# A change to a kernel

A Trainium2 kernel in raw Bass. Each change is traced through the code before it is run; then its result is given, and at the end why.

## The inputs

From the reference program:

~~~python
D_MODEL = 1024
BATCH = 1
SEQ = 256
DEPTH = 2
HEAD_DIM = 64
N_SB = 6
N_DSA = 6
N_IDX = 8
IDX_DIM = 64
TOPK_MAX = 256
N_HG = 4
HG_DK = 128
HG_DV = 64
D_FF = 4 * D_MODEL
ROPE_THETA = 500000.0
ROT_DIM = HEAD_DIM // 4
Q_BLOCK = 128
HG_CHUNK = 64
EPS = 1e-6
F_MIN = 1e-12
NEG = -1e30
W_SB = N_SB * HEAD_DIM
W_DSA = N_DSA * HEAD_DIM
W_HF = N_HG * HG_DK
W_HV = N_HG * HG_DV
IDX_SCALE = (IDX_DIM * N_IDX) ** -0.5
SPLITS = (W_SB, W_SB, W_SB,
          W_DSA, HEAD_DIM, HEAD_DIM,
          N_IDX * IDX_DIM, IDX_DIM, N_IDX,
          W_HF, W_HF, W_HV, W_HV,
          D_MODEL, D_MODEL, D_MODEL)
D_IN = sum(SPLITS)
DEPTH_2 = 1
MEM_LEN = 256
GRID_W = 64
NA_HEADS = D_MODEL // (2 * HEAD_DIM)
NA_WIN_ROWS = 8
NA_WIN_COLS = 16
DIL_PAIRS = ((128, 1), (512, 4), (2048, 16))
DIL_GROUPS = len(DIL_PAIRS)
DIL_HEADS_PER_GROUP = D_MODEL // (4 * HEAD_DIM)
DIL_HEADS = DIL_GROUPS * DIL_HEADS_PER_GROUP
DIL_BLOCK = 128
MEM_HEADS = 4
T5_BUCKETS = 32
T5_MAX_DIST = 1024
def setup_inputs(seed=0):
    out = dict(first_inputs(seed))
    for name, value in second_inputs(seed + 1).items():
        if name != "x":
            out[name + "_2"] = value
    return out
def setup_inputs(seed=0):
    import zlib
    import numpy as np
    out = dict(_drawn_inputs(seed))
    spreads = {}
    factors = {'norm_mix': 3.234,
     'qn_dsa': 5.829,
     'kn_dsa': 6.961,
     'hgrn_lb': 3.562,
     'hgrn_onorm': 4.469,
     'g_mix_2': 8.0,
     'qk_gain_2': 4.251,
     't5_table_2': 4.041,
     'g_mem_2': 8.0,
     'b_r1_2': 64.0,
     'b_r2_2': 34.768,
     'na_rpb_2': 4.558,
     'g_ffn_2': 8.0}
    for name, (base, spread) in spreads.items():
        noise = np.random.default_rng([zlib.crc32(name.encode()), seed]).standard_normal(out[name].shape)
        drawn = base * np.exp(spread * noise) if base else spread * noise
        out[name] = jnp.asarray(drawn.astype(out[name].dtype))
    for name, factor in factors.items():
        out[name] = (out[name] * factor).astype(out[name].dtype)
    return out
~~~

## The kernel

This version passes the check below. Parts that the changes do not touch are left out, as marked.

~~~python
import math
from contextlib import ExitStack
import numpy as np
import concourse.bass as bass
from concourse import mybir
F32 = mybir.dt.float32
U32 = mybir.dt.uint32
ALU = mybir.AluOpType
ACT = mybir.ActivationFunctionType
AX = mybir.AxisListType
P = 128
T = 256
NT = T // P
D = 1024
KD = D // P
# ... lines 16 to 37 left out
GRID = 64
N_EXP, N_GRP, EPG = 32, 4, 8
# ... lines 40 to 43 left out
QUADS = N_EXP // 4
# ... lines 45 to 61 left out
def chunks_of_layer(l):
# ... lines 63 to 69 left out
    return [((l, key), 0 if key == "kv" else l, name, r0, 8, c0, w) for key, name, r0, c0, w in c]
def chunks_of_block2():
    c = [(("p", j), "w_in_2", 0, 512 * j, 512) for j in P_ORDER]
    c += [(("wo", j), "w_out_2", 0, 512 * j, 512) for j in range(2)]
    return [((2, key), 0, name, r0, 8, c0, w) for key, name, r0, c0, w in c]
# ... lines 75 to 151 left out
class Banks:
# ... lines 153 to 157 left out
    def give(self, key, long=False, told=True):
# ... lines 159 to 164 left out
        self.give_at(key, b, told)
    def give_at(self, key, b, told=True):
        assert key not in self.at, key
        self.at[key] = (b, self.uses[b], self.fulls[b] if told else None)
        self.uses[b] += 1
        self.fulls[b] += told
    def bank(self, key):
        return self.at[key][0]
    def full(self, key):
        b, _, f = self.at[key]
        return self.full_sem[b], f + 1
    def freed(self, key):
        b, u, _ = self.at[key]
        return self.free_sem[b], u + 1
# ... lines 179 to 181 left out
def build(nc, a, out):
    ctx = ExitStack()
    with ctx:
        ctx.enter_context(nc.allow_non_contiguous_dma(reason="parameter columns of a few KiB"))
        def sb(name, shape, dt=F32):
            return ctx.enter_context(nc.sbuf_tensor(name, shape, dt))
        def sem(name):
            return ctx.enter_context(nc.semaphore(name))
# ... lines 190 to 339 left out
        X = Cutter(region, REGION)
        ffn_squares = X.cut(NT, D)
        xg, yslot = X.cut(KD, P), X.cut(D)
        quad_hid, aTq = X.cut(512), X.cut(4, P)
        gateT = yslot[:, 512:768]
# ... lines 345 to 349 left out
        put = Cutter(region, at_put + 72 + 48 + 192, at_put).cut(T)
# ... lines 351 to 357 left out
                      hT_flat.rearrange("p (e f) -> p e f", e=2)]
        wslot += [None, own_slot[:, :, :]]
        S = Cutter(region, at_six + 4096 + P, at_six)
        aT = [S.cut(4, T) for _ in range(2)]
        gate = [S.cut(T) for _ in range(2)]
        sgm = [S.cut(T) for _ in range(2)]
        hm = [S.cut(T) for _ in range(4)]
        zeros = S.cut(P)
        overflow = sb("overflow", [1, 8], mybir.dt.int32)
        psum = [ctx.enter_context(nc.psum_tensor(f"bank{b}", [P, 512], F32)) for b in range(8)]
        NA_ROW = NA_HEADS * 15 * 31
        kv_dram = nc.dram_tensor("mem_kv_rows", [P, NT * 512], F32, kind="Internal").ap()
        na_dram = nc.dram_tensor("na_bias_rows", [GRID, NA_ROW], F32, kind="Internal").ap()
        t5_row_dram = nc.dram_tensor("t5_rows", [12, 512], F32, kind="Internal").ap()
        t5_dram = nc.dram_tensor("t5_bias_rows", [12, P, 512], F32, kind="Internal").ap()
        gate_dram = nc.dram_tensor("gate_rows", [N_EXP, T], F32, kind="Internal").ap()
        bank_full = [sem(f"bank{b}_full") for b in range(8)]
        bank_free = [sem(f"bank{b}_free") for b in range(8)]
        slot_full = [sem(f"slot{j}_full") for j in range(MSLOTS)]
        (x_late_loaded, first_half_loaded, down_chunk_used, consts_loaded, x_loaded, first_loaded, eps_set, act_step, dve_step, ss_ready, ffn_squared, ffn_summed,
         rs_ready, diag_ready, log1p_ready, exp_z_ready, sp_ready, sba_ready, head_sums, head_std, R_ready, sig_ready, f_ready,
         logf_ready, level_exponents, level_exps, level_ready, o_sums, o_std, og_ready, rel_used, rowmax_ready,
         exps_ready, probs_ready, probsT_used, gates_ready, mix_ready, hid_ready, lb_shifted, lb_exps,
# ... lines 381 to 387 stand in the diff
             "logf_ready level_exponents level_exps level_ready o_sums o_std og_ready rel_used rowmax_ready "
             "exps_ready probs_ready probsT_used gates_ready mix_ready hid_ready lb_shifted lb_exps "
             "mem_loaded kv_stored kv_loaded dense_turned dense_hT t5_loaded t5_masked t5_stored t5_copied bias_loaded seg_squared seg_sums seg_std seg_normed "
# ... lines 391 to 397 stand in the diff
        NCH = len(chunks)
        chunk_at = {c[0]: n for n, c in enumerate(chunks)}
        arrive, slot_total = [], [0] * MSLOTS
        for n, c in enumerate(chunks):
            slot_total[n % SLOTS] += 16 * {"w_br": 3, "w_down": 2}.get(c[2], 1)
            arrive.append((slot_full[n % SLOTS], slot_total[n % SLOTS]))
        exp_arrive = []
        for m in range(QUADS * QCH):
            j = EXP_SLOT[m % MSLOTS]
            slot_total[j] += 32 if j == HALVES else 16
            exp_arrive.append((slot_full[j], slot_total[j]))
        def slot(n):
            return ring[:, n % SLOTS, :, :]
        bk = Banks(bank_full, bank_free)
        last_use = [None] * NCH
        def used(chunk, key):
            last_use[chunk_at[chunk]] = bk.full(key)
        def give_turns(l, name, half):
            for j in (2 * half, 2 * half + 1):
                bk.give((l, name, j))
        for l in range(DEPTH):
            if l == 0:
                give_turns(l, "hT", 0)
# ... lines 421 to 433 left out
            for s in MIX:
# ... lines 435 to 453 left out
                elif s[0] == "u":
                    for h in (2 * s[1], 2 * s[1] + 1):
                        bk.give_at((l, "u", h), bk.bank((l, "z", h)))
# ... lines 457 to 486 left out
            for j, m in enumerate(PRODUCTS):
                bk.give_at((l, "down", m), RING if j == RING else (bk.turn + j) % RING)
# ... lines 489 to 513 left out
        for pair in PAIR_ORDER:
            for i in range(NT):
# ... lines 516 to 519 left out
                elif pair < 6:
                    c0 = P - P * i
                    segs = [(PTt(8 + 2 * g + pair - 4), PTt(14 + 2 * g + pair - 4),
                             heads_of(PPi, 3072 + 256 * g + P * (pair - 4))) for g in range(DIL_G)]
                    bias = [[dil_rows[:, 0:2, 2 * (pair - 4) + hh, c0:c0 + T], dil_rows[:, 2, 2 * (pair - 4) + hh, c0:c0 + T]]
# ... lines 525 to 534 left out
        for st in B2:
# ... lines 536 to 541 left out
            elif st[0] == "dl":
                if st[1] == DIL_UNITS:
                    bk.ring = 4
                    bk.turn = bk.bank((2, "p", P_ORDER[-1], 1)) + 1
# ... lines 546 to 553 left out
            elif st[0] == "w" and st[3] == WO_FIRST:
                _, n, i, _ = st
                if n == 0:
                    bk.give_at((2, "wo", 0, i), 4 + i)
# ... lines 558 to 563 left out
            used((2, ("wo", n)), (2, "wo", n, 1))
        for i in range(NT):
            bk.give((2, "router", i))
        give_turns(2, "h2T", 1)
        bk.give((2, "rank"))
        bk.give_at((2, "gateT"), 7)
        for r in range(4):
            bk.give_at((2, "y", r), 4 + r)
        exp_last, n_used = [], 0
        for q in range(QUADS):
            if q == 0:
                for n in range(2):
                    bk.give_at((2, "xg", 0, n), n)
            for j in range(2):
                bk.give_at((2, "up", q, j), 2 + j)
                for c in range(3):
                    n_used += 1
                    exp_last.append((expert_chunk_used, n_used))
                exp_last.append(bk.full((2, "up", q, j)))
                if j == 0:
                    bk.give_at((2, "put", q), 0)
            if q + 1 < QUADS:
                for n in range(2):
                    bk.give_at((2, "xg", q + 1, n), n)
# ... lines 588 to 593 stand in the diff
            exp_last.append(bk.full((2, "eo", q, 1)))
        ROUNDS = N_EXP // 2
        base2 = list(bk.uses)
        segments = [(mem_kv, 0, 4, 5, 1.0, 0), (PP, 1536, 12, 2, 0.125, 4), (PP, 2304, 12, 3, 1.0, 5),
                    (PP, 3840, 4, 4, 0.125, 7), (PP, 0, 8, 0, 0.125, 0), (PP, 512, 8, 1, 1.0, 1)]
        tiles2 = [(PP, 128 * c) for c in range(8)] + [(PP, 1536 + 128 * c) for c in range(12)] + \
                 [(PP, 3840), (PP, 3968), (kv, 0), (kv, 128)]
        x_there = [[[(x_loaded, 16)] * NT, [(x_late_loaded, 16)] * NT]] + \
            [[[bk.freed((l, w, n, i) if w == "wo" else (l, w, DOWN_THERE[n][i])) for i in range(NT)] for n in range(2)]
             for l, w in ((0, "wo"), (0, "down"), (1, "wo"), (1, "down"), (2, "wo"))]
        mem_there = [[(mem_loaded, 16)] * NT] * 2
        down_done = [[bk.freed((l, "down", m)) for m in PRODUCTS] for l in range(DEPTH)]
        norms = [(x, x_there[0], (0, "hT"), g_mix[:, 0, :], hR, junk_mix),
                 (mem_rows, mem_there, (2, "memT"), g_mem2, memT, junk_mix),
                 (x, x_there[1], (0, "h2T"), g_mlp[:, 0, :], hT, junk_mlp),
                 (x, x_there[2], (1, "hT"), g_mix[:, 1, :], hR, junk_mix),
                 (x, x_there[3], (1, "h2T"), g_mlp[:, 1, :], hT, junk_mlp),
                 (x, x_there[4], (2, "hT"), g_mix2, hT, xn2[:, 0, :]),
                 (x, x_there[5], (2, "h2T"), g_ffn2, hT, ffn_squares[:, 0, :])]
        N_MIX, N_MEM, N_MLP, N_P, N_FFN = (0, 3), 1, (2, 4), 5, 6
        ACT_TURNS = {n: (0, 1) if n in (N_MIX[1], N_P) else (0, 2) for n in range(N_FFN)}
        def hid_done(l, tile):
            return hid_ready, 16 * l + 2 * (tile // 4 + 1)
        def up_weights(l, c):
            w = slot(chunk_at[(l, ("up", c))])
            return [[w[:, 4 * kh:4 * kh + 4, 256 * fh:256 * fh + 256] for kh in range(2)] for fh in range(2)]
        def gate_weights(l, c):
            w = slot(chunk_at[(l, ("g", c))])
            return [[w[:, 4 * kh:4 * kh + 4, 256 * fh:256 * fh + 256] for kh in range(2)] for fh in range(2)]
        def gate_sums(l, c):
            own_, a21 = own_quarters, gate_weights(l, c)[1][0]
            if c == 4:
                return own_[:, 0], own_[:, 1], a21, own_[:, 2]
            return own_[:, 3], low_quarters[:, 0], a21, low_quarters[:, 1]
        def h_quarters():
            return [[hT[:, 4 * kh:4 * kh + 4, P * i:P * i + P] for i in range(NT)] for kh in range(2)]
        def down_weights(l, c4):
            v = slot(chunk_at[(l, ("down", c4))]).rearrange("p (h t n) f -> p h t n f", h=2, t=2)
            return [[v[:, h, :, n, :] for n in range(2)] for h in range(2)]
        def down_rows(c4):
            v = hid.rearrange("p (h f) (i t) -> p h f i t", h=2, i=NT)
            return [[v[:, h, 2 * c4:2 * c4 + 2, i, :] for h in range(2)] for i in range(NT)]
        def load_chunk(queue, m):
            q, c = m // QCH, m % QCH
            es = slice(4 * q, 4 * q + 4)
            j = EXP_SLOT[m % MSLOTS]
# ... lines 640 to 647 stand in the diff
            if c < 8:
                r0 = 256 * (c % 4)
                src = a["w1_2" if c < 4 else "w3_2"][0, es, r0:r0 + 256, :].rearrange("e (p k) n -> p e (k n)", p=P)
            else:
                r0 = P * (c - 8)
                src = a["w2_2"][0, es, r0:r0 + P, :].rearrange("e p n -> p e n")
            if j != HALVES:
                queue.dma_start(dst, src).then_inc(exp_arrive[m][0], 16)
            else:
                for h in range(2):
                    queue.dma_start(two_halves[h], src[:, 2 * h:2 * h + 2, :]).then_inc(exp_arrive[m][0], 16)
        def load_expert(queue, q, ex):
            src = a[("w1_2", "w3_2", "w2_2")[q % 3]][0, bass.ds(ex, 1), :, :].rearrange("e (k p) n -> p (e k) n", p=P)
            dst = wslot[q]
            if q % 3 == 2:
                dst = dst.rearrange("p k n -> p (k n)").rearrange("p (k n) -> p k n", k=4)
            queue.dma_start(dst, src).then_inc(slot_full[q], 16)
        def load_expert_chunks(queue):
            for m in range(QUADS * QCH):
                if m >= MSLOTS:
                    queue.wait_ge(*exp_last[m - MSLOTS])
                elif EXP_SLOT[m] in (8, 9):
                    queue.wait_ge(*bk.freed((2, "dl", DIL_UNITS - 1, 1, 1)))
# ... lines 671 to 673 left out
                elif EXP_SLOT[m] in (6, 7):
                    queue.wait_ge(*bk.freed((2, "dl", NA_UNITS - 1, 0, 1)))
                elif EXP_SLOT[m] == HALVES:
                    queue.wait_ge(ffn_squared, 2 * NT)
                    queue.wait_ge(*bk.freed((2, "router", NT - 1)))
                elif EXP_SLOT[m] < SLOTS:
                    queue.wait_ge(*last_use[NCH - SLOTS + (EXP_SLOT[m] - NCH) % SLOTS])
                else:
                    queue.wait_ge(*bk.freed((2, "pair", KD - 1)))
# ... lines 683 to 685 left out
        def _(sp):
# ... lines 687 to 693 left out
            for n, (_, l, name, r0, kt, c0, w) in enumerate(chunks):
# ... lines 695 to 703 left out
                if name == "w_br":
                    k = 0
                    for part, kk in (("w_br_sb", 3), ("w_br_dsa", 3), ("w_br_hgrn", 2)):
                        src = a[part][l, :, c0:c0 + w].rearrange("(k p) n -> p k n", p=P)
                        sp.dma_start(s[:, k:k + kk, 0:w], src).then_inc(arrive[n][0], 16)
                        k += kk
                elif name == "w_down":
                    for h in range(2):
                        rows = slice(D_FF // 2 * h + r0, D_FF // 2 * h + r0 + 2 * P)
                        sp.dma_start(s[:, 4 * h:4 * h + 4, :].rearrange("p (t n) f -> p t (n f)", t=2),
                                     a[name][l, rows, :].rearrange("(t p) n -> p t n", p=P)).then_inc(arrive[n][0], 16)
                else:
                    src = a[name][l, r0:r0 + kt * P, c0:c0 + w].rearrange("(k p) n -> p k n", p=P)
# ... lines 717 to 730 left out
            for r in range(4):
                i, n = r % 2, r // 2
                sp.wait_ge(*bk.freed((2, "y", 2 * i + n)))
                cs = slice(512 * n, 512 * n + 512)
                sp.dma_start(out.rearrange("b (i p) d -> p (b i) d", p=P)[:, i, cs], x_out[:, i, cs]
# ... lines 736 to 738 left out
        def _(pool):
# ... lines 740 to 743 left out
            rows, cols = 15, 31
# ... lines 745 to 760 left out
            for r in range(2):
                for h in range(NA_HEADS):
                    src = bass.AP(tensor=na_dram.tensor, offset=(h * rows + 5 - r) * cols + 15,
                                  ap=[[NA_ROW - 1, GRID], [cols, 6], [1, GRID]])
# ... lines 765 to 773 left out
        def _(pe):
            mm, turn = nc.tensor.matmul, nc.tensor.transpose
            def bank_of(key):
                if bk.at[key][1]:
                    pe.wait_ge(*bk.before(key))
                return psum[bk.bank(key)]
            def full(ins, key):
                ins.then_inc(bank_full[bk.bank(key)], 1)
# ... lines 782 to 785 left out
            def wait_freed(keys):
                last = {}
                for k in keys:
                    s, v = bk.freed(k)
                    last[bk.bank(k)] = max(v, last.get(bk.bank(k), 0))
                for b in sorted(last):
                    pe.wait_ge(bank_free[b], last[b])
            def turn_half(n, half):
# ... lines 794 to 796 left out
                for j in (2 * half, 2 * half + 1):
                    b = bank_of((l, name, j))
# ... lines 799 to 806 left out
            def feature_major(key, w, act, halves=(0, 1)):
                b = bank_of(key) if 0 in halves else psum[bk.bank(key)]
# ... lines 809 to 812 left out
            def token_major(key, w, act, i, halves=(0, 1)):
                b, cols = bank_of(key) if 0 in halves else psum[bk.bank(key)], w.shape[2]
                for k in range(4 * halves[0], 4 * halves[-1] + 4):
                    t = mm(b[:, 0:cols], act(k)[:, i * P:(i + 1) * P], w[:, k, :],
# ... lines 817 to 835 left out
            def attention(at, kind, u):
                segs, i, _ = at.duos[u]
                U = at.first + u
                if kind == "dl":
                    for part, (g0, g1) in enumerate(at.parts(u)):
                        b = [bank_of((at.tag, "dl", u, part, hh)) for hh in range(2)]
                        for g in range(g0, g1):
                            q, kk, _ = segs[g]
                            for hh in range(2):
                                r = slice(HD * hh, HD * hh + HD)
# ... lines 846 to 849 left out
                elif kind == "dt":
                    pe.wait_ge(probs_ready, U + 1)
                    p = at.prb(u)
                    for g in range(len(segs)):
                        b = bank_of((at.tag, "dt", u, g))
# ... lines 855 to 859 left out
                elif kind == "dp":
                    key = (at.tag, "pair", u // 2)
                    b = bank_of(key) if u % 2 == 0 else psum[bk.bank(key)]
                    wait_freed([(at.tag, "dt", u, g) for g in range(len(segs))])
                    last = NT * len(segs) - 1
                    for g, (_, _, v) in enumerate(segs):
                        for kt in range(NT):
                            n = NT * g + kt
                            for hh in range(2):
                                c = 2 * T * g + T * hh + P * kt
                                t = mm(b[HD * hh:HD * hh + HD, i * P:(i + 1) * P], v[hh][kt], at.prT[U % 2][:, c:c + P],
                                       start=(n == 0), stop=(n == last))
                    t.then_inc(probsT_used, 1)
            def gate_product(l, c, t2, m):
# ... lines 874 to 886 left out
                if m in GATE_STARTS:
                    bank_of((l, GATE_STARTS[m], c, t2))
                name, place = UP_PLACE[m]
                b = psum[bk.bank((l, {"ux": "gx", "uy": "gy"}[name], c, t2))][:, P * place:P * place + P]
# ... lines 891 to 895 left out
            for l in range(DEPTH):
# ... lines 897 to 899 left out
                for name, cols, _ in projections(l)[1:7 if l == 0 else 6]:
                    if name == "hi":
                        pe.wait_ge(consts_loaded, 32)
                        pe.wait_ge(diag_ready, l + 1)
                        b = bank_of((l, "rsb"))
# ... lines 905 to 913 left out
                    for i in range(NT):
                        token_major((l, name, i), w[:, :, 0:cols],
                                    raw_tile if name != "kv" else lambda k: memT[:, k, :], i)
                wait_freed([(l, "rsb")])
                for s in MIX:
# ... lines 919 to 925 left out
                    elif kind == "rt":
                        pe.wait_ge(R_ready, l + 1)
                        b, c = bank_of(key), s[1]
# ... lines 929 to 932 left out
                    elif kind in FM:
                        rows = [slice(HD * hh, HD * hh + HD) for hh in range(2)]
# ... lines 935 to 939 left out
                    elif kind == "t5":
                        if l == 0:
                            pe.wait_ge(t5_loaded, 48)
                            for g in range(DIL_G):
                                b = bank_of((2, "t5", g))
# ... lines 945 to 947 left out
                    elif kind == "z":
                        c = s[1]
                        wait_freed([(l, n, c) for n in ("sq", "sk")])
                        b = [bank_of((l, "z", 2 * c + hh)) for hh in range(2)]
                        for hh, r in enumerate(rows):
                            mm(b[hh][:, 0:T], skT[r, c, 0:P], sqT[r, c, :], start=True, stop=False)
                        for hh, r in enumerate(rows):
                            t = mm(b[hh][:, T:T + P], skT[r, c, P:T], sqT[r, c, P:T], start=False, stop=True)
                            full(t, (l, "z", 2 * c + hh))
                    elif kind == "u":
                        pe.wait_ge(sp_ready, l * 3 + s[1] + 1)
                        c = s[1]
                        b = [bank_of((l, "u", 2 * c + hh)) for hh in range(2)]
# ... lines 961 to 965 left out
                    elif kind == "o":
# ... lines 967 to 970 left out
                        b = bank_of(key)
# ... lines 972 to 979 left out
                    elif kind == "ix":
# ... lines 981 to 983 left out
                        r, b = slice(64 * (j % 2), 64 * (j % 2) + 64), bank_of(key)
                        t = mm(b[:, 0:T], RT[r, 4 + j // 2, i * P:(i + 1) * P], RT[r, 8, :], start=True, stop=True)
                        full(t, key)
                    elif kind == "hx":
                        pe.wait_ge(level_ready, l * 8 + 1)
                        b = bank_of(key)
# ... lines 990 to 992 left out
                    elif kind == "hl":
# ... lines 994 to 996 left out
                        b = bank_of(key)
# ... lines 998 to 1004 left out
                    elif kind == "ho":
                        wait_freed([(l, "hi", 0), (l, "hi", 1), (l, "hx"), (l, "hl", 8, 0), (l, "hl", 8, 1)])
                        b = bank_of(key)
# ... lines 1008 to 1014 left out
                    elif kind == "oht":
                        pe.wait_ge(og_ready, l + 1)
                        b = bank_of(key)
# ... lines 1018 to 1026 left out
                for m in range(KD):
                    w = arrived((l, ("br", m // 4)))[:, :, P * (m % 4):P * (m % 4) + P]
                    b = bank_of((l, "yab", m))
# ... lines 1030 to 1034 left out
                    b = bank_of((l, "yh", m))
# ... lines 1036 to 1049 left out
                def up_product(c, t2, m):
# ... lines 1051 to 1055 left out
                    b = psum[bk.bank((l, name, c, t2))][:, P * place:P * place + P]
# ... lines 1057 to 1061 left out
                for t2 in range(2):
                    bank_of((l, "uy", 0, t2))
                    up_product(0, t2, "m1")
                turn_half(N_MLP[l], 1)
                pe.wait_ge(up_sums_ready, 8 * l + 1)
                pe.wait_ge(h_sums_ready, 4 * l + 1)
# ... lines 1068 to 1070 left out
                for t2 in range(2):
                    bank_of((l, "ux", 0, t2))
                    up_product(0, t2, "m2")
                    up_product(0, t2, "m3")
                pe.wait_ge(h_sums_ready, 4 * l + 4)
# ... lines 1076 to 1078 left out
                for c in range(1, 8):
                    arrived((l, ("up", c)))
                    pe.wait_ge(up_sums_ready, 8 * l + c + 1)
                    for t2 in range(2):
                        bank_of((l, "uy", c, t2))
                        bank_of((l, "ux", c, t2))
                        for m in UP_ORDER:
                            up_product(c, t2, m)
                for c4 in range(8):
                    arrived((l, ("down", c4)))
                    pe.wait_ge(*hid_done(l, 17 + 2 * c4))
                    pe.wait_ge(sums_ready, 8 * l + c4 + 1)
# ... lines 1091 to 1095 left out
                    for m in PRODUCTS:
                        key, (left, right) = (l, "down", m), factors[m]
                        b = bank_of(key) if c4 == 0 else psum[bk.bank(key)]
# ... lines 1099 to 1108 left out
            for st in B2:
# ... lines 1110 to 1114 left out
                elif kind == "pt":
# ... lines 1116 to 1119 left out
                    b = bank_of((2, "pt", c2))
# ... lines 1121 to 1137 left out
                elif kind == "w":
# ... lines 1139 to 1142 left out
                    b = bank_of(key) if k == WO_FIRST else psum[bk.bank(key)]
# ... lines 1144 to 1152 left out
            def spin(b, n):
                for _ in range(n):
                    mm(psum[b][:, :], ident, oT2_rows, start=True, stop=True)
# ... lines 1156 to 1165 left out
            b, chosen = bank_of((2, "rank")), fine[4]
# ... lines 1167 to 1175 left out
            def turn_tables():
                pe.wait_ge(gates_made, 1)
                b = bank_of((2, "gateT"))
# ... lines 1179 to 1181 left out
            def turn_puts(q):
                pe.wait_ge(put0_ready, q + 1)
                b = bank_of((2, "put", q))
                for i in range(NT):
                    t = turn(b[:, P * i:P * i + P], pick[:, i, :], ident)
                full(t, (2, "put", q))
            def gather_rows(q, n, tiles):
                key = (2, "xg", q, n)
                b = bank_of(key) if tiles[0] == 0 else psum[bk.bank(key)]
                for k in tiles:
                    for i in range(NT):
                        t = mm(b[:, P * k:P * k + P], x_rows[:, i, 2 * n + k // 2, k % 2, :],
                               pick[:, i, :], start=(i == 0), stop=(i == NT - 1))
                if tiles[-1] == 3:
                    full(t, key)
            def gather(q):
                pe.wait_ge(pick_ready, q + 1)
                gather_rows(q, 0, (0, 1, 2, 3))
                gather_rows(q, 1, (0, 1, 2, 3) if q else (0, 1))
            def expert_chunk(m):
                pe.wait_ge(*exp_arrive[m])
                j = EXP_SLOT[m % MSLOTS]
                if j == HALVES:
# ... lines 1205 to 1218 stand in the diff
                for j in range(2):
                    b = bank_of((2, "up", q, j))
                    for c in range(4):
                        if q == 0 and j == 0 and c == 1:
                            gather_rows(0, 1, (2, 3))
                        if j == 0 and c % 2 == 0:
                            wait_freed([(2, "xg", q, c // 2)])
                        if q == QUADS - 1 and j == 1 and c:
                            for _ in range(3):
                                mm(psum[1][:, :], ident, x[:, 0, 0:512], start=True, stop=True)
                        w = expert_chunk(QCH * q + 4 * j + c)
                        for k in range(2):
                            for e in range(4):
                                t = mm(b[32 * e:32 * e + 32, :], xg[:, 2 * c + k, 32 * e:32 * e + 32], w[e][:, 512 * k:512 * k + 512],
                                       start=(c == 0 and k == 0), stop=(c == 3 and k == 1))
                        if c < 3:
                            t.then_inc(expert_chunk_used, 1)
                    full(t, (2, "up", q, j))
                    if j == 0:
                        turn_puts(q)
                        if q == 0:
                            turn_tables()
                if q + 1 < QUADS:
                    gather(q + 1)
                b = bank_of((2, "turn", q))
                pe.wait_ge(*bk.freed((2, "up", q, 1)))
# ... lines 1245 to 1270 stand in the diff
                wait_freed([(2, "y", q) for q in range(4)])
                for j in range(4):
                    for k in (2 * j, 2 * j + 1):
                        for i in range(NT):
                            c = T * (k % 2) + P * i
                            t = turn(psum[j][:, c:c + P], x[:, i, k * P:(k + 1) * P], ident)
                    t.then_inc(dense_turned, 1)
                pe.wait_ge(dense_hT, 4)
                for q in range(4):
                    i, n = q // 2, q % 2
                    t = mm(psum[4 + q][:, :], ident, x_out[:, i, 512 * n:512 * n + 512], start=True, stop=False)
                    if q >= 2:
                        t.then_inc(dense_step, 1)
                with pe.Fori(0, ROUNDS) as it:
                    for e in range(2):
                        for j in range(2):
                            q = 3 * e + j
                            pe.wait_ge(slot_full[q], it * 16 + (slot_total[q] + 16))
                        for m in range(4):
                            pe.wait_ge(bank_free[m], it * 2 + (base2[m] + e))
                            for j in range(2):
                                for k in range(KD):
                                    t = mm(psum[m][:, T * j:T * j + T], wslot[3 * e + j][:, k, P * m:P * m + P],
# ... lines 1294 to 1298 left out
                        for k in range(4):
                            pe.wait_ge(aT_ready, it * 8 + (4 * e + k + 1))
                            for r in range(4):
                                i, n = r // 2, r % 2
                                t = mm(psum[4 + r][:, :], aT[e][:, k, i * P:(i + 1) * P],
# ... lines 1304 to 1306 left out
                for q in range(4):
                    i, n = q // 2, q % 2
                    t = mm(psum[4 + q][:, :], zeros, x_out[:, i, 512 * n:512 * n + 512], start=False, stop=True)
                t.then_inc(dense_step, 1)
        @block.scalar
        def _(act):
# ... lines 1313 to 1318 left out
            def read(key):
                act.wait_ge(*bk.full(key))
                return psum[bk.bank(key)]
            def free(ins, key):
                ins.then_inc(bank_free[bk.bank(key)], 1)
# ... lines 1324 to 1341 left out
            def seg_square(j):
                buf, col, nh, g, sc, c = segments[j]
                w = nh * HD
                for i in range(NT):
                    keys = [(0, "kv", i)] if j == 0 else \
                        [(2, "p", cc, i) for cc in range(col // 512, (col + w - 1) // 512 + 1)]
                    for k in keys:
                        act.wait_ge(*bk.freed(k))
# ... lines 1350 to 1358 left out
            def attention(at, kind, u):
                segs, i, _ = at.duos[u]
                U, w = at.first + u, T * len(at.duos[u][0])
                if kind == "dl":
                    if len(at.parts(u)) > 1:
                        act.wait_ge(rowmax_ready, at.in_parts(u))
                    for hh in range(2):
                        if len(at.parts(u)) == 1:
                            act.wait_ge(*bk.freed((at.tag, "dl", u, 0, hh)))
# ... lines 1368 to 1377 left out
                elif kind == "dp" and u % 2 == 1:
                    act.wait_ge(probsT_used, U + 1)
                    key = (at.tag, "pair", u // 2)
                    free(A_(at.pair_out(u // 2), psum[bk.bank(key)][:, 0:T], ACT.Copy), key)
            act.wait_ge(eps_set, 1)
            for l in range(DEPTH):
# ... lines 1384 to 1418 left out
                for s in MIX:
# ... lines 1420 to 1426 left out
                    elif kind == "gf":
                        c, t2 = s[1:]
                        act.wait_ge(*bk.freed((l, "gy", c, t2)))
# ... lines 1430 to 1432 left out
                    elif kind == "gs":
                        n = 24 - LATE_GATES
                        for m in range(n):
                            act.wait_ge(*bk.freed((l, "g", m)))
# ... lines 1437 to 1439 left out
                    elif kind == "hq":
                        m = s[1]
                        act.wait_ge(*bk.freed((l, "hg", m) if m < 2 else (l, "hq", m - 2)))
# ... lines 1443 to 1462 left out
                    elif kind == "u":
                        two = sbL[:, 2 * s[1]:2 * s[1] + 2, :]
                        for h in (2 * s[1], 2 * s[1] + 1):
                            act.wait_ge(*bk.freed((l, "u", h)))
# ... lines 1467 to 1491 left out
                for n in range(16):
                    c, t2 = n // 2, n % 2
                    A_(corners[t2][:, 6, :], read((l, "uy", c, t2))[:, 0:P], ACT.Copy).then_inc(m1_copied, 1)
                    act.wait_ge(*bk.freed((l, "uy", c, t2)))
# ... lines 1496 to 1524 left out
            for half in range(2):
                for i in range(NT):
# ... lines 1527 to 1530 left out
                    cs = slice(512 * half, 512 * half + 512)
                    A_(ffn_squares[:, i, cs], src[:, i, cs], ACT.Square, accum_out=ss_ffn[:, i, half:half + 1]
# ... lines 1533 to 1543 left out
            for q in range(QUADS):
                A_(quad_hid, read((2, "up", q, 0))[:, :], ACT.Sigmoid).then_inc(experts_up, 1)
                key = (2, "put", q)
                free(A_(put, read(key)[:, 0:T], ACT.Copy), key)
                key = (2, "turn", q)
                free(A_(aTq, read(key)[:, :].rearrange("p (k s) -> p k s", k=4), ACT.Copy), key)
                key = (2, "eo", q, 0)
                free(A_(yslot[:, 0:512], read(key)[:, :], ACT.Copy), key)
            act.wait_ge(overflow_known, 1)
            more = act.value_load(overflow[0:1, 0:1], min_val=0, max_val=1)
            with act.If(more > 0):
                for j in range(4):
                    act.wait_ge(dense_turned, j + 1)
                    for k in (2 * j, 2 * j + 1):
                        t = A_(hT[:, k, :], psum[j][:, T * (k % 2):T * (k % 2) + T], ACT.Copy, scale=g_ffn2[:, k:k + 1])
                    t.then_inc(dense_hT, 1)
                with act.Fori(0, ROUNDS) as it:
                    for e in range(2):
                        for m in range(4):
# ... lines 1563 to 1567 left out
                            A_(sgm[m % 2], psum[m][:, 0:T], ACT.Sigmoid).then_inc(sig2_ready, 1)
        @block.vector
        def _(dve):
# ... lines 1571 to 1576 left out
            def read(key):
                dve.wait_ge(*bk.full(key))
                return psum[bk.bank(key)]
            def free(ins, key):
                ins.then_inc(bank_free[bk.bank(key)], 1)
            def own(key):
                dve.wait_ge(*bk.freed(key))
# ... lines 1584 to 1630 left out
            def attention(at, kind, u):
# ... lines 1632 to 1634 left out
                if kind == "dl":
# ... lines 1636 to 1647 left out
                    for part, (g0, g1) in enumerate(parts):
# ... lines 1649 to 1685 left out
            def up_weight_sums(l, c):
# ... lines 1687 to 1692 left out
                V.tensor_tensor(s4, a12, s2, ALU.subtract).then_inc(up_sums_ready, 1)
            def up_row_sums(l, half):
# ... lines 1695 to 1698 left out
                if half == 0:
                    V.tensor_tensor(t1, b12, b11, ALU.subtract).then_inc(h_sums_ready, 1)
                else:
                    dve.wait_ge(h_sums_ready, 4 * l + 1)
                    V.tensor_tensor(t2, b22, t1, ALU.subtract).then_inc(h_sums_ready, 1)
                    V.tensor_tensor(t3, b22, b12, ALU.subtract).then_inc(h_sums_ready, 1)
                    dve.wait_ge(h_sums_ready, 4 * l + 2)
                    V.tensor_tensor(t4, t2, b21, ALU.subtract).then_inc(h_sums_ready, 1)
            def up_corners(l, c, t2):
# ... lines 1708 to 1713 left out
                dve.wait_ge(m1_copied, 16 * l + 2 * c + t2 + 1)
# ... lines 1715 to 1749 left out
            def down_sums(l, c4):
# ... lines 1751 to 1766 left out
                V.tensor_tensor(asum[:, 4], a12, a22, ALU.subtract).then_inc(sums_ready, 1)
            for l in range(DEPTH):
# ... lines 1769 to 1771 left out
                for n in ("d", "iq", "ik"):
                    for i in range(NT):
                        dve.wait_ge(*bk.freed((l, n, i)))
# ... lines 1775 to 1804 left out
                rsb = psum[bk.bank((l, "rsb"))][:, 0:T].unsqueeze(1)
# ... lines 1806 to 1817 left out
                for s in MIX:
# ... lines 1819 to 1824 left out
                    elif kind == "t5" and l == 0:
                        for g in range(DIL_G):
                            key, cs = (2, "t5", g), slice(512 * g, 512 * g + 512)
                            free(V.tensor_tensor(t5_rows[:, cs], read(key)[0:4, :], t5_rows[:, cs], ALU.add), key)
                            own(key)
                            V.tensor_copy(t5_rows[:, cs], t5_rows[:, cs]).then_inc(t5_masked, 1)
# ... lines 1831 to 1844 left out
                    elif kind == "hp":
                        for m in range(N_HG):
                            dve.wait_ge(*bk.freed((l, "hf", m)))
# ... lines 1848 to 1860 left out
                    elif kind == "ix":
                        i, j = s[1], s[2]
                        n = l * 16 + 8 * i + j
                        dve.wait_ge(*bk.freed(key))
# ... lines 1865 to 1938 left out
                    elif kind == "ho":
                        dve.wait_ge(*bk.freed(key))
# ... lines 1941 to 1974 left out
                V.tensor_scalar(neg_rs, rs[:, N_MLP[l], :], -1.0, None, ALU.mult).then_inc(neg_rs_ready, 1)
# ... lines 1976 to 1984 left out
                dve.wait_ge(neg_rs_ready, l + 1)
# ... lines 1986 to 2070 left out
            def picks_of_quad(q):
                if q:
                    dve.wait_ge(*bk.full((2, "put", q - 1)))
# ... lines 2074 to 2101 left out
            free(V.tensor_scalar(overflow[0:1, 0:1], one[10][0:1, 0, :], float(CAP), None, ALU.is_gt), (2, "rank"))
            own((2, "rank"))
            V.tensor_copy(overflow[0:1, 1:2], overflow[0:1, 0:1]).then_inc(overflow_known, 1)
            V.scalar_tensor_tensor(out=fine[2], in0=fine[0], scalar=float(CAP), in1=fine[5], op0=ALU.is_gt,
                                   op1=ALU.mult).then_inc(gates_made, 1)
            rows_of_quad(0)
            puts_of_quad(0)
            for q in range(QUADS):
                dve.wait_ge(experts_up, q + 1)
                key = (2, "up", q, 0)
                free(V.tensor_tensor(quad_hid, psum[bk.bank(key)][:, :], quad_hid, ALU.mult), key)
                own(key)
                if q == 0:
                    t = V.tensor_copy(gateT[0:N_EXP, :], read((2, "gateT"))[0:N_EXP, 0:T])
                    free(t, (2, "gateT"))
                    own((2, "gateT"))
                    V.tensor_copy(gateT[N_EXP:N_EXP + 1, 0:8], gateT[0:1, 0:8]).then_inc(gateT_ready, 1)
                if q + 1 < QUADS:
                    picks_of_quad(q + 1)
                key = (2, "up", q, 1)
                free(V.tensor_tensor(quad_hid, read(key)[:, :], quad_hid, ALU.mult), key)
                if q + 1 < QUADS:
                    rows_of_quad(q + 1)
                    puts_of_quad(q + 1)
# ... lines 2126 to 2132 stand in the diff
                dve.wait_ge(sums_done, r + 1)
                free(V.scalar_tensor_tensor(out=x_out[:, i, 512 * n:512 * n + 512], in0=xs, scalar=sd[:, N_FFN, i:i + 1],
                                            in1=psum[bk.bank(key)][:, :], op0=ALU.mult, op1=ALU.add), key)
            dve.wait_ge(overflow_known, 1)
            more = dve.value_load(overflow[0:1, 0:1], min_val=0, max_val=1)
            with dve.If(more > 0):
                V.memset(zeros, 0.0).then_inc(zeros_set, 1)
                with dve.Fori(0, ROUNDS) as it:
                    for e in range(2):
                        dve.wait_ge(gate_row[e], it * 16 + 16)
                        dve.wait_ge(dense_step, it * 2 + (e + 1))
                        for m in range(4):
                            g = 4 * e + m
                            a_, b_ = psum[m][:, 0:T], psum[m][:, T:2 * T]
                            dve.wait_ge(sig2_ready, it * 8 + (g + 1))
                            V.tensor_tensor(hm[2 * (m % 2)], a_, sgm[m % 2], ALU.mult).then_inc(dve_step, 1)
                            dve.wait_ge(dve_step, it * 8 + (steps[0] + g + 1))
                            V.tensor_tensor(hm[2 * (m % 2) + 1], b_, hm[2 * (m % 2)], ALU.mult
                                            ).then_inc(bank_free[m], 1)
                            dve.wait_ge(bank_free[m], it * 2 + (base2[m] + e + 1))
                            V.tensor_tensor(aT[e][:, m, :], hm[2 * (m % 2) + 1], gate[e], ALU.mult
                                            ).then_inc(aT_ready, 1)
                dve.wait_ge(dense_step, N_EXP + 3)
                for q in range(4):
                    i, n = q // 2, q % 2
                    V.tensor_copy(x_out[:, i, 512 * n:512 * n + 512], psum[4 + q][:, :]).then_inc(dense_rows, 1)
# ... lines 2159 to 2170 left out
def host_constants(v):
# ... lines 2172 to 2174 left out
    cols, live = host_parameters(v)
    cols += [-(p >= j).astype(f), -np.ones((P, P), f)]
    sbmask = np.concatenate([past, np.ones((P, P), f), past], axis=1)
    cols += [(sbmask - 1) * f(1e30)]
    t = np.arange(T)[None, :]
    cols += [(t <= p + P * i).astype(f) for i in range(NT)]
    for lev in range(1, 8):
        h = HG_CHUNK >> (lev - 1)
        cols.append(((p // (2 * h) == j // (2 * h)) & (p % (2 * h) < h) & (j % (2 * h) >= h)).astype(f))
    cols.append(np.eye(P, dtype=f))
    cols.append(np.broadcast_to((t % HG_CHUNK != 0).astype(f), (P, T)))
    inv = f(500000.0) ** (-(np.arange(8, dtype=f) * f(2.0)) / f(16))
    ang = np.arange(T, dtype=f)[:, None] * inv[None, :].astype(f)
    for fn in (np.cos, np.sin):
        cols += [fn(ang[i * P:(i + 1) * P]).astype(f) for i in range(NT)]
    c, k = (np.arange(P) % GRID)[:, None], np.arange(GRID)[None, :]
    c0 = np.clip(c - 8, 0, GRID - 16)
    cols.append(np.where((k >= c0) & (k < c0 + 16), 0, NEG).astype(f))
    cols += [np.eye(P, dtype=f)] + live + [sbmask]
    cols.append(np.broadcast_to((N_EXP - np.arange(N_EXP)).astype(f), (P, N_EXP)))
    cols.append(np.broadcast_to((1 + np.arange(CAP)).astype(f), (P, CAP)))
    main = np.ascontiguousarray(np.concatenate(cols, axis=1))
# ... lines 2197 to 2201 left out
    for g, (win, dil) in enumerate(DIL):
# ... lines 2203 to 2221 left out
~~~

## The check

Each version is built for the chip and then run in the instruction-level simulator with its race detector on. The run must end, and the outputs must be finite and agree with the reference within bounds. A version can fail by a data race, a semaphore race, a deadlock, NaN or inf, wrong values, a read of memory that it has not written, or a refusal by the build. The simulator fills memory that was never written with NaN and refuses most reads of bytes that still belong to an earlier tile.

## Change 1, to the kernel above

~~~diff
--- before.py
+++ after.py
@@ -381,7 +381,7 @@
          mem_loaded, kv_stored, kv_loaded, dense_turned, dense_hT, t5_loaded, t5_masked, t5_stored, t5_copied, bias_loaded, seg_squared, seg_sums, seg_std, seg_normed,
          router_shifted, router_exps, gates_made, gateT_ready, gate_stored, aT_ready, sig2_ready,
          dense_rows, out_stored, na_stored, zeros_set, picks_made, pick_ready, put0_ready, h_rows_ready, overflow_known, experts_up, dense_step, expert_chunk_used, sums_done,
-         sums_ready, neg_rs_ready, up_sums_ready, h_sums_ready, m1_copied, last_half_loaded,
+         sums_ready, neg_rs_ready, up_sums_ready, h_sums_ready, m1_copied, last_half_loaded, last_quarter_loaded,
          gate_sums_ready, gate_rows_ready, gate_m1_copied, late_gates_ready) = [sem(n) for n in (
              "x_late_loaded first_half_loaded down_chunk_used consts_loaded x_loaded first_loaded eps_set act_step dve_step ss_ready ffn_squared ffn_summed "
              "rs_ready diag_ready log1p_ready exp_z_ready sp_ready sba_ready head_sums head_std R_ready sig_ready f_ready "
@@ -391,7 +391,7 @@
              "router_shifted router_exps gates_made gateT_ready gate_stored aT_ready sig2_ready "
              "dense_rows out_stored na_stored zeros_set "
              "picks_made pick_ready put0_ready h_rows_ready overflow_known experts_up dense_step expert_chunk_used sums_done "
-             "sums_ready neg_rs_ready up_sums_ready h_sums_ready m1_copied last_half_loaded "
+             "sums_ready neg_rs_ready up_sums_ready h_sums_ready m1_copied last_half_loaded last_quarter_loaded "
              "gate_sums_ready gate_rows_ready gate_m1_copied late_gates_ready").split()]
         gate_row = [sem(f"gate_row{j}") for j in range(2)]
         chunks = chunks_of_layer(0) + chunks_of_layer(1) + chunks_of_block2()
@@ -588,6 +588,8 @@
             bk.give_at((2, "turn", q), 2)
             for n in range(2):
                 bk.give_at((2, "eo", q, n), 3 - n)
+            if q == QUADS - 1:
+                bk.give_at((2, "eo", q, 2), 0)
             for c in range(3):
                 n_used += 1
                 exp_last.append((expert_chunk_used, n_used))
@@ -640,8 +642,8 @@
             if j != HALVES:
                 dst = wslot[j].rearrange("p k n -> p (k n)").rearrange("p (e f) -> p e f", e=4)
             if m == QUADS * QCH - 1:
-                for n, loaded in ((0, exp_arrive[m][0]), (1, last_half_loaded)):
-                    cs = slice(512 * n, 512 * n + 512)
+                for c0, c1, loaded in ((0, 512, exp_arrive[m][0]), (512, 768, last_half_loaded), (768, 1024, last_quarter_loaded)):
+                    cs = slice(c0, c1)
                     queue.dma_start(dst[:, :, cs], a["w2_2"][0, es, P * (c - 8):P * (c - 7), cs].rearrange("e p n -> p e n")
                                     ).then_inc(loaded, 16)
                 return
@@ -1205,14 +1207,15 @@
                     return [two_halves[e // 2][:, e % 2, :] for e in range(4)]
                 four = wslot[j].rearrange("p k n -> p (k n)").rearrange("p (e f) -> p e f", e=4)
                 return [four[:, e, :] for e in range(4)]
-            def scatter(q, n):
-                pe.wait_ge(*bk.freed((2, "eo", q, n)))
+            def scatter(q, n, quarter=None):
+                pe.wait_ge(*bk.freed((2, "eo", q, 2 if quarter == 1 else n)))
+                cs = slice(0, 512) if quarter is None else slice(256 * quarter, 256 * quarter + 256)
                 for i in range(NT):
                     key = (2, "y", 2 * i + n)
                     b = bank_of(key) if q == 0 else psum[bk.bank(key)]
-                    t = mm(b[:, :], put[:, P * i:P * i + P], yslot[:, 512 * n:512 * n + 512],
-                           start=(q == 0), stop=(q == QUADS - 1))
-                    if q == QUADS - 1:
+                    t = mm(b[:, cs], put[:, P * i:P * i + P], yslot[:, 512 * n + cs.start:512 * n + cs.stop],
+                           start=(q == 0), stop=(q == QUADS - 1 and quarter != 0))
+                    if q == QUADS - 1 and quarter != 0:
                         t.then_inc(sums_done, 1)
             gather(0)
             for q in range(QUADS):
@@ -1245,26 +1248,34 @@
                 for k in range(4):
                     t = turn(b[:, P * k:P * k + P], quad_hid[:, P * k:P * k + P], ident)
                 full(t, (2, "turn", q))
-                outs = [bank_of((2, "eo", q, n)) for n in range(2)]
+                last = q == QUADS - 1
+                outs = [(bank_of((2, "eo", q, n)), c0, cols) for n, (c0, cols) in
+                        enumerate(((0, 512), (512, 256), (768, 256)) if last else ((0, 512), (512, 512)))]
                 wait_freed([(2, "turn", q)])
                 for c in range(4):
                     if q == QUADS - 1 and c in (1, 2):
                         for _ in range(3):
                             mm(psum[1][:, :], ident, x[:, 0, 0:512], start=True, stop=True)
                     w = expert_chunk(QCH * q + 8 + c)
-                    for n in range(2):
-                        if n and c == 3 and q == QUADS - 1:
-                            pe.wait_ge(last_half_loaded, 16)
+                    for n, (b, c0, cols) in enumerate(outs):
+                        if n and c == 3 and last:
+                            pe.wait_ge((last_half_loaded, last_quarter_loaded)[n - 1], 16)
+                        if n == 2 and c == 3:
+                            wait_freed([(2, "put", q)])
+                            scatter(q, 0)
                         for e in range(4):
-                            t = mm(outs[n][32 * e:32 * e + 32, :], aTq[:, c, 32 * e:32 * e + 32],
-                                   w[e][:, 512 * n:512 * n + 512], start=(c == 0), stop=(c == 3))
+                            t = mm(b[32 * e:32 * e + 32, 0:cols], aTq[:, c, 32 * e:32 * e + 32],
+                                   w[e][:, c0:c0 + cols], start=(c == 0), stop=(c == 3))
                         if c == 3:
                             full(t, (2, "eo", q, n))
                     if c < 3:
                         t.then_inc(expert_chunk_used, 1)
-                wait_freed([(2, "put", q)])
-                for n in range(2):
-                    scatter(q, n)
+                if not last:
+                    wait_freed([(2, "put", q)])
+                    for n in range(2):
+                        scatter(q, n)
+            for quarter in range(2):
+                scatter(QUADS - 1, 1, quarter)
             pe.wait_ge(overflow_known, 1)
             more = pe.value_load(overflow[0:1, 0:1], min_val=0, max_val=1)
             with pe.If(more > 0):
@@ -2126,7 +2137,12 @@
                 if q == 0:
                     dve.wait_ge(gate_stored, 16)
                 key = (2, "eo", q, 1)
-                free(V.tensor_copy(yslot[:, 512:1024], read(key)[:, :]), key)
+                if q < QUADS - 1:
+                    free(V.tensor_copy(yslot[:, 512:1024], read(key)[:, :]), key)
+                else:
+                    free(V.tensor_copy(yslot[:, 512:768], read(key)[:, 0:256]), key)
+                    key = (2, "eo", q, 2)
+                    free(V.tensor_copy(yslot[:, 768:1024], read(key)[:, 0:256]), key)
             for r in range(4):
                 i, n = r % 2, r // 2
                 key, xs = (2, "y", 2 * i + n), x[:, i, 512 * n:512 * n + 512]
~~~

### Trace

1. The hunks in order.
 - Semaphore list: `last_quarter_loaded` is added to the tuple of names and to the string, both after `last_half_loaded`.
 - Bank plan: for q = QUADS-1 = 7, `bk.give_at((2, "eo", q, 2), 0)`, on bank 0.
 - `load_chunk`: the last chunk's DMA is cut into three, columns 0:512, 512:768 and 768:1024, each with its own semaphore.
 - `scatter`: takes a quarter. Waits, columns, stop flag and `sums_done` change.
 - PE down products: `outs` becomes a list of (bank, c0, cols). The last quad has three outputs, and scatter(q, 0) moves between outputs 1 and 2 at c == 3.
 - DVE: the last quad's yslot copy is split into two copies with two frees.

2. Names. The tuple and the string both gain one name at the same position, so the unpacking count stays equal. One semaphore is added. The total is not printed in full: bank_full and bank_free take 16, slot_full takes MSLOTS, and the printed tuple adds about a hundred. The Trainium skill gives 256 on the core, of which some are reserved, so one more should still fit.

3. Loads. The final chunk m = 8·12-1 = 95 has c = 11 and rows P*3. The slices 0:512, 512:768 and 768:1024 tile 0:1024. Each DMA increments 16 on a different semaphore: exp_arrive[95][0], last_half_loaded, last_quarter_loaded. exp_arrive counts 16 for this chunk unless j == HALVES. `dst` exists only if j != HALVES, and the earlier code already used `dst` here, so the slot choice is unchanged. The quarter's destination is waited on before its read: `pe.wait_ge((last_half_loaded, last_quarter_loaded)[n - 1], 16)` gives last_half for n = 1 and last_quarter for n = 2. Both have one increment of 16. Legal access: three dims, 256 contiguous floats.

4. Bank 0 in quad 7. Who used it before? The order of gives in iteration q = 6 is xg 7,0 on bank 0 (after put 6). In q = 7: put 7 on bank 0, then eo 7,2 on bank 0. PE order is xg(7,0), put 7 via turn_puts(7), then eo(7,2). The give order matches the issue order. `bank_of` waits for the free before it, and that prior use is put 7, freed by ACT's `free(A_(put, read(key)...), key)`. Is a deadlock possible? ACT does put 7 after Sigmoid of up(7,0), and both need only earlier PE work. It closes.

5. Does the added use shift later counts? `base2 = list(bk.uses)` is taken after the loop, so base2[0] grows by one. The dense path waits `bank_free[m]` ≥ it*2 + base2[m] + e. The DVE free of eo 2 supplies the extra increment on bank_free[0]. In the dense branch the transposes write psum[0..3], preceded by `wait_freed([(2,"y",q)...])`. The y frees follow the DVE eo copies in DVE order, so bank 0 has been read by then.

6. bank_full for key eo 2: `self.fulls[b]` gains one, and the PE's `full(t, (2,"eo",q,n))` with n = 2 increments bank_full[0]. DVE reads with `read(key)`, waiting for the count after put 7's. exp_last appends only eo 1 as the final mark, index 95, which no load waits for. Is the c == 3 mark of earlier quads unaltered? Yes, those have n = 0, 1 as before.

7. What about the spin matmuls in quad 7: `mm(psum[1][:, :], ident, x[...])`? Bank 1 held xg(7,1), read before. The eo banks are 3 for n = 0, 2 for n = 1 and 0 for n = 2, so no clash. The turn bank is 2. `bank_of(eo 1)` on bank 2 waits for turn's free, as before.

8. `outs` for n = 0, 1, 2. Bank 3 takes columns 0:512, bank 2 0:256, bank 0 0:256. Products write `b[32e:32e+32, 0:cols]` with `w[e][:, c0:c0+cols]`. start on c == 0 clears one bank × quadrant each, with e choosing a separate quadrant. Each group is alone in its region. w[e] is [128, 1024]: 768+256 = 1024.

9. For c < 3, `t.then_inc(expert_chunk_used, 1)` takes the last t, from n = 2, e = 3, in order after the others. For c == 3, the scatter between does not disturb it: t is reassigned in the e loop before `full`.

10. scatter(7, 0) inside, before n = 2's c = 3 products. It waits eo(7,0) freed: ACT copies yslot[:, 0:512] after `full` of n = 0, which PE has issued already. ACT also needs aTq first, done. The put wait: put 7's free. Does scatter wait on anything that depends on n = 2? No. It writes banks 4 and 6 by keys y (2i + 0), i.e. y0 on bank 4 and y2 on bank 6, and sums_done becomes 1, 2. No cycle.

11. In scatter, does `start=(q == 0)` at quad 7 stay False? Yes. quarter None gives stop True. Then after the loop: scatter(7,1,0) waits `freed(eo 7,1)`, on columns cs 0:256 of banks 5 and 7, reading yslot 512:768, stop False, no increment. scatter(7,1,1) waits `freed(eo 7,2)`, columns 256:512, yslot 768:1024, stop True, sums_done 3, 4. Columns 0:256 never receive stop=True. Could a read of an unstopped group be refused? The Trainium skill's PSUM page states that last_mm has no observable hardware effect and that a synchronised read of a partial sum is allowed. Bits were set by q = 0 over all 512 columns, so quarters accumulate. No new start clears them.

12. Order of sums_done versus DVE. DVE for r: i = r%2, n = r//2, key y(2i+n), waiting sums_done ≥ r+1. PE issues (n=0,i=0), (0,1), (1,0), (1,1), so r matches. For r = 2 the key is y1: its quarter-0 matmul was issued before its quarter-1 matmul, whose increment is 3, and PE matmuls complete in order. The quarter 0 writes are therefore covered.

13. Semaphore freed values: eo(7,1) on bank 2, incremented by the first DVE copy. eo(7,2) is bank 0's use index plus one. Are other increments on bank_free[0] possible before? put 7 from ACT is previous, with PE's bank_of waiting on it before the eo 2 products and DVE's free following. The order is causal. The same holds on bank_full[0].

14. WAR on yslot[:, 512:1024] at q = 7. gateT is yslot[:, 512:768], guarded at q == 0 only. The copy at q = 7 overwrites data that scatter(6, 1) reads. What orders it? DVE waits for eo(7,1) full, by PE products after scatter(6,1) in PE order. For the 768:1024 copy, eo(7,2) full is later still. ACT's copy to yslot[:, 0:512] is ordered likewise.

15. `put` buffer overwrite: ACT's put is written once per quad. scatter(7, ·) reads put 7, and nothing writes it later. The scratch `S` region may alias yslot or put; DVE's `V.memset(zeros)` comes after all r frees, the last of which follows sums_done 4. ACT's dense hT writes follow dense_turned, after the y frees. DVE's read and free of y banks needs the sums.

16. Engine collisions. While PE writes eo 2's products in bank 0, DVE copies bank 2 and ACT copies bank 3. PE writes banks 4 and 6 in scatter(7,0), while DVE does not read them until sums_done. DVE reads bank 4 at r = 0 while PE writes bank 5 or 7. `mm` spin on bank 1 has no reader. `for q in 7` bank 0: the ACT put read ended before `bank_of`.

17. DVE's own order. In quad 7 the first copy waits eo(7,1), which PE issues before scatter(7,0). The second waits eo(7,2), which needs the ACT free of eo(7,0) only. ACT's last step does not depend on DVE. Nothing cycles. `before` is not printed; its behaviour follows from the printed counts.

18. `scatter` for q < 7: quarter None, cs 0:512, `512 * n + cs.start` gives the old columns; `quarter == 1` is False, so it waits on n. The arithmetic is the same as before.

19. Weighing: the riskiest new access is the third output in bank 0, closed by `bank_of` waiting on put 7's free and by DVE's free counted in base2. The unstopped column half still accumulates, by bits set at q = 0. No fault was found; the forecast is a pass, the remaining doubt being the check's handling of a group that stops on only part of its columns.

Verdict before the run: it passes the check (chance of passing: 85 in 100).

### Result

The version passed the check. It also gave the right result on a Trainium2 chip.

## Why change 1 passed

A near version failed with a data race:

~~~text
PsumBankConflict: PSUM bank conflict (core 0): PE WRITE(bank2) and the earlier DVE READ(bank2) both use PSUM bank 2, partitions 0-31, and nothing orders them: the earlier instruction is DVE instruction #1295 and engine PE is only synchronized with DVE instructions through #1294.
Prior Instruction I-10104 : DVE TensorCopy wait:S[bank2_full]>=110 out=[dt.float32@region_set+3584:[[31474, 128], [1, 256]]] in=[dt.float32@bank2_set:[[512, 128], [1, 256]]]  update:S[bank2_free]++1
[cut]
~~~

From that version to this one:

~~~diff
--- before.py
+++ after.py
@@ -590,5 +590,5 @@
                 bk.give_at((2, "eo", q, n), 3 - n)
             if q == QUADS - 1:
-                bk.give_at((2, "eo", q, 2), 2)
+                bk.give_at((2, "eo", q, 2), 0)
             for c in range(3):
                 n_used += 1
@@ -1215,13 +1215,7 @@
                     b = bank_of(key) if q == 0 else psum[bk.bank(key)]
                     t = mm(b[:, cs], put[:, P * i:P * i + P], yslot[:, 512 * n + cs.start:512 * n + cs.stop],
-                           start=(q == 0), stop=(q == QUADS - 1))
+                           start=(q == 0), stop=(q == QUADS - 1 and quarter != 0))
                     if q == QUADS - 1 and quarter != 0:
                         t.then_inc(sums_done, 1)
-            def last_products(w, c0, c1):
-                b = psum[bk.bank((2, "eo", QUADS - 1, 1))]
-                for e in range(4):
-                    t = mm(b[32 * e:32 * e + 32, c0:c1], aTq[:, 3, 32 * e:32 * e + 32], w[e][:, 512 + c0:512 + c1],
-                           start=False, stop=True)
-                return t
             gather(0)
             for q in range(QUADS):
@@ -1255,5 +1249,7 @@
                     t = turn(b[:, P * k:P * k + P], quad_hid[:, P * k:P * k + P], ident)
                 full(t, (2, "turn", q))
-                outs = [bank_of((2, "eo", q, n)) for n in range(2)]
+                last = q == QUADS - 1
+                outs = [(bank_of((2, "eo", q, n)), c0, cols) for n, (c0, cols) in
+                        enumerate(((0, 512), (512, 256), (768, 256)) if last else ((0, 512), (512, 512)))]
                 wait_freed([(2, "turn", q)])
                 for c in range(4):
@@ -1262,22 +1258,21 @@
                             mm(psum[1][:, :], ident, x[:, 0, 0:512], start=True, stop=True)
                     w = expert_chunk(QCH * q + 8 + c)
-                    for n in range(2):
-                        if n and c == 3 and q == QUADS - 1:
-                            pe.wait_ge(last_half_loaded, 16)
-                            full(last_products(w, 0, 256), (2, "eo", q, 1))
-                            break
+                    for n, (b, c0, cols) in enumerate(outs):
+                        if n and c == 3 and last:
+                            pe.wait_ge((last_half_loaded, last_quarter_loaded)[n - 1], 16)
+                        if n == 2 and c == 3:
+                            wait_freed([(2, "put", q)])
+                            scatter(q, 0)
                         for e in range(4):
-                            t = mm(outs[n][32 * e:32 * e + 32, :], aTq[:, c, 32 * e:32 * e + 32],
-                                   w[e][:, 512 * n:512 * n + 512], start=(c == 0), stop=(c == 3))
+                            t = mm(b[32 * e:32 * e + 32, 0:cols], aTq[:, c, 32 * e:32 * e + 32],
+                                   w[e][:, c0:c0 + cols], start=(c == 0), stop=(c == 3))
                         if c == 3:
                             full(t, (2, "eo", q, n))
                     if c < 3:
                         t.then_inc(expert_chunk_used, 1)
-                wait_freed([(2, "put", q)])
-                scatter(q, 0)
-                if q < QUADS - 1:
-                    scatter(q, 1)
-            pe.wait_ge(last_quarter_loaded, 16)
-            full(last_products(w, 256, 512), (2, "eo", QUADS - 1, 2))
+                if not last:
+                    wait_freed([(2, "put", q)])
+                    for n in range(2):
+                        scatter(q, n)
             for quarter in range(2):
                 scatter(QUADS - 1, 1, quarter)
@@ -2148,5 +2143,5 @@
                     free(V.tensor_copy(yslot[:, 512:768], read(key)[:, 0:256]), key)
                     key = (2, "eo", q, 2)
-                    free(V.tensor_copy(yslot[:, 768:1024], read(key)[:, 256:512]), key)
+                    free(V.tensor_copy(yslot[:, 768:1024], read(key)[:, 0:256]), key)
             for r in range(4):
                 i, n = r % 2, r // 2
~~~

The easiest place to break is the DVE copy of the first quarter, which overlaps PE's last products for the second. The rule, from the message and the skill's PSUM page, is that two engines may not touch one bank and quadrant unordered, even in disjoint columns. `bk.give_at((2, "eo", q, 2), 0)` puts the second quarter in bank 0, while DVE reads `(2, "eo", q, 1)` in bank 2. `bank_of` waits until ACT has freed `put` in bank 0, and the DVE copies each wait on their own full count.

The near version gave `(2, "eo", q, 2)` bank 2. After `full(last_products(w, 0, 256), (2, "eo", q, 1))`, PE waited for `last_quarter_loaded` and ACT's frees, and for none of DVE's, before `last_products(w, 256, 512)`. The message gives the read as a TensorCopy of 256 columns from the start of bank 2, DVE instruction #1295, with PE synchronized only through #1294. It does not name the PE instruction; that is likely `last_products(w, 256, 512)`. The first wait on that copy's free came later, in `scatter(QUADS - 1, 1, quarter)`.

The trace in hindsight. The forecast was right. Steps 4 and 16 decide it: bank 0 is free before the new output, and DVE reads bank 2 meanwhile.

False in detail:
- Step 2, "about a hundred": the tuple has 85 names with the new one.
- Step 16, "ACT copies bank 3" during eo 2's products: its c < 3 products precede `full` of eo 0, and at c = 3 `scatter(q, 0)` first waits for ACT's free.
- Step 17, "needs the ACT free of eo(7,0) only": it also needs `put` freed and `last_quarter_loaded` at 16.
- Step 17, "does not depend on DVE": ACT's `turn` read needs DVE's free of `(2, "up", q, 1)`. No cycle follows.

The pass settles step 11's doubt about the split stop. Step 15's aliasing rested on a guess.

To carry over. When a PSUM output is split so that one part is evacuated while TensorE still produces the other, check that the parts lie in different banks or quadrants, or that something, such as a wait on the reader's free, orders the later write after the read; disjoint columns of one bank and quadrant are not enough.
